# A change to a kernel

A Trainium2 kernel in raw Bass. Each change is traced through the code before it is run; then its result is given, and at the end why.

## The inputs

From the reference program:

~~~python
D_MODEL = 1024
BATCH = 1
SEQ = 512
DEPTH = 2
DEC_BATCH = 8
DEC_SEQ = 8
PAST_LEN = 512
PAGE_SIZE = 128
N_A_LAYERS = DEPTH // 2
N_B_LAYERS = DEPTH - N_A_LAYERS
HGRN_EXPAND = 128
H_A = D_MODEL // HGRN_EXPAND
DK_A = HGRN_EXPAND
DV_A = D_MODEL // H_A
CHUNK_A = 64
H_B = 16
HD_B = D_MODEL // H_B
Q_BLOCK = 128
D_FF = 4 * D_MODEL
EPS = 1e-6
SB_BIAS_INIT = -6.0
kernel_name = 'yoco_hgrn2_stickbreaking_decoder_step'
_drawn_inputs = setup_inputs
def setup_inputs(seed: int = 0) -> dict:
    key = jax.random.key(seed)
    ks = jax.random.split(key, 24)
    f32 = jnp.float32
    n_pages = PAST_LEN // PAGE_SIZE
    n_used = DEC_BATCH * n_pages
    n_pool = n_used + max(n_used // 4, 1)
    nrm = jax.random.normal
    page_table = jax.random.permutation(ks[0], n_pool)[:n_used].reshape(DEC_BATCH, n_pages).astype(jnp.int32)
    return {
        'x_prompt': nrm(ks[1], (BATCH, SEQ, D_MODEL), f32),
        'x_sample': nrm(ks[2], (DEC_BATCH, DEC_SEQ, D_MODEL), f32),
        'state_hgrn': 0.5 * nrm(ks[3], (N_A_LAYERS, DEC_BATCH, H_A, DK_A, DV_A), f32),
        'cache_k': nrm(ks[4], (n_pool, PAGE_SIZE, H_B, HD_B), f32),
        'cache_v': nrm(ks[5], (n_pool, PAGE_SIZE, H_B, HD_B), f32),
        'page_table': page_table,
        'lb_logits': 0.5 * nrm(ks[6], (N_A_LAYERS + 1, D_MODEL), f32),
        'w_in_a': nrm(ks[7], (N_A_LAYERS, D_MODEL, 4 * D_MODEL), f32) * D_MODEL ** -0.5,
        'g_onorm_a': 1.0 + 0.02 * nrm(ks[8], (N_A_LAYERS, D_MODEL), f32),
        'w_out_a': nrm(ks[9], (N_A_LAYERS, D_MODEL, D_MODEL), f32) * D_MODEL ** -0.5,
        'w_kv': nrm(ks[10], (D_MODEL, 2 * D_MODEL), f32) * D_MODEL ** -0.5,
        'g_kv': 1.0 + 0.02 * nrm(ks[11], (D_MODEL,), f32),
        'w_q_b': nrm(ks[12], (N_B_LAYERS, D_MODEL, D_MODEL), f32) * D_MODEL ** -0.5,
        'w_out_b': nrm(ks[13], (N_B_LAYERS, D_MODEL, D_MODEL), f32) * D_MODEL ** -0.5,
        'sb_bias': SB_BIAS_INIT + 0.1 * nrm(ks[19], (N_B_LAYERS, H_B), f32),
        'w_up': nrm(ks[14], (DEPTH, D_MODEL, D_FF), f32) * D_MODEL ** -0.5,
        'w_down': nrm(ks[15], (DEPTH, D_FF, D_MODEL), f32) * D_FF ** -0.5,
        'g_mix': 1.0 + 0.02 * nrm(ks[16], (DEPTH, D_MODEL), f32),
        'g_mlp': 1.0 + 0.02 * nrm(ks[17], (DEPTH, D_MODEL), f32),
        'g_final': 1.0 + 0.02 * nrm(ks[18], (D_MODEL,), f32),
    }
def setup_inputs(seed=0):
    import zlib
    import numpy as np
    out = dict(_drawn_inputs(seed))
    spreads = {}
    factors = {'g_onorm_a': 15.601,
     'g_kv': 21.85,
     'sb_bias': 64.0,
     'g_final': 24.414,
     'g_mlp': 4.853,
     'w_q_b': 8.0,
     'w_out_b': 8.0}
    for name, (base, spread) in spreads.items():
        noise = np.random.default_rng([zlib.crc32(name.encode()), seed]).standard_normal(out[name].shape)
        drawn = base * np.exp(spread * noise) if base else spread * noise
        out[name] = __import__('jax').numpy.asarray(drawn.astype(out[name].dtype))
    for name, factor in factors.items():
        out[name] = (out[name] * factor).astype(out[name].dtype)
    return out
~~~

## The kernel

This version passes the check below. Parts that the changes do not touch are left out, as marked.

~~~python
from contextlib import ExitStack
import concourse.bass as bass
from concourse import mybir
from concourse.alu_op_type import AluOpType as ALU
ACT = mybir.ActivationFunctionType
F32 = mybir.dt.float32
F32R = mybir.dt.float32r
U32 = mybir.dt.uint32
I32 = mybir.dt.int32
P = 128
DM = 1024
NB = DM // P
SEQ = 512
NSEQ = 8
NEW = 8
SMP = NSEQ * NEW
T = SEQ + SMP
HALF = T // 2
CH = 128
NCH = SEQ // CH
H_B = 16
HD = DM // H_B
NPAIR = H_B // 2
# ... lines 24 to 39 left out
    def __init__(self, sem, base=0, i=0, per=0):
        self.sem, self.base, self.i, self.per, self.k = sem, base, i, per, 0
# ... lines 42 to 49 left out
def yoco_step(nc, x_prompt, x_sample, state_hgrn, cache_k, cache_v, page_table, lb_logits, w_in_a,
# ... lines 51 to 53 left out
    with ctx:
# ... lines 55 to 71 left out
        ident = sb("ident", [P, P])
# ... lines 73 to 92 left out
        hT = sb("hT", [P, NB, T])
        wraw0, whi0, wlo0 = sb("wraw0", [P, 8, 256]), sb("whi0", [P, 8, 256], F32R), sb("wlo0", [P, 8, 256], F32R)
# ... lines 95 to 101 left out
        xb_hi = sb("xb_hi", [P, NB, T], F32R)
        xb_lo = sb("xb_lo", [P, NB, T], F32R)
# ... lines 104 to 134 left out
        (uh1, Am1, KT, zbS, tlS, RS, pastO, newE, newO, QB, Oc, kvn, zbN, tlN, qnew, bias_neg) = arena(
            xa_at, [("uh1", [P, 1280], F32R), ("Am1", [P, 1280], F32), ("KT", [P, NPAIR, 2, P], F32),
                    ("zbS", [P, 512], F32), ("tlS", [P, 512], F32), ("RS", [P, 512], F32), ("pastO", [P, NPAIR, SMP], F32),
                    ("newE", [P, NPAIR, SMP], F32), ("newO", [P, NPAIR, SMP], F32), ("QB", [P, NPAIR, 4 * NEW], F32),
                    ("Oc", [P, P], F32), ("kvn", [P, 2, P], F32), ("zbN", [SMP, 2, SMP], F32),
                    ("tlN", [P, 2, SMP], F32), ("qnew", [P, 2, SMP], F32), ("bias_neg", [P, 2, P], F32)])
# ... lines 141 to 150 left out
        acc = [ps(f"acc{s}", [P, 2, 512]) for s in range(2)]
        pL = ps("pL", [P, 2, 512])
# ... lines 153 to 155 left out
        TB, ZB = acc[1][:, 0, :], acc[1][:, 1, :]
# ... lines 157 to 161 left out
        def sem(name):
            return ctx.enter_context(nc.semaphore(name))
        raw_landed = [sem(f"raw_landed{s}") for s in range(2)]
        hi_done = sem("hi_done")
        lo_done = sem("lo_done")
        unit_done = sem("unit_done")
        acc_free = [sem(f"acc_free{a}") for a in range(2)]
# ... lines 169 to 207 left out
        kv_hi, kv_lo, kv_done, kv_free, kv_stored = (sem(n) for n in ("kv_hi", "kv_lo", "kv_done", "kv_free", "kv_stored"))
        B_full, R_full, N_free, AV_full, AV_free = (sem(n) for n in ("B_full", "R_full", "N_free", "AV_full", "AV_free"))
        B_free = [sem(f"B_free{b}") for b in range(2)]
        k_hi, q_hi, q_new, kq_lo, soft, sp_done, u_hi, u_lo, la_done, a_done = (sem(n) for n in (
            "k_hi", "q_hi", "q_new", "kq_lo", "soft", "sp_done", "u_hi", "u_lo", "la_done", "a_done"))
        n_dve, n_act, n_pe = sem("n_dve"), sem("n_act"), sem("n_pe")
        row_chain, qb_zero, QB_ready = sem("row_chain"), sem("qb_zero"), sem("QB_ready")
        kp_landed = [sem(f"kp_landed{n}") for n in range(2)]
        vp_landed = sem("vp_landed")
# ... lines 217 to 223 stand in the diff
        U_Q = U_MLP0 + 2 * FCH * NB
        U_OB = U_Q + NB
        U_MLP1 = U_OB + NB
        U_END = U_MLP1 + 2 * FCH * NB
        X_F, X_N0, X_HG, X_N1 = 0, 2 * NB, 3 * NB, 4 * NB
        X_HID0 = 5 * NB
        X_Q = X_HID0 + FCH * NB
        X_KV = X_Q + NB
        X_OB = X_KV + NB
        X_N3 = X_OB + NB
        X_HID1 = X_N3 + NB
        n_norm = {"mlp0": 0, "mix1": 1, "mlp1": 2, "final": 3}
        n_app = {"first": 0, "mix0": 2, "mlp0": 3, "q": 4, "kv": 5, "mlp1": 6}
# ... lines 237 to 246 left out
        def accv(a):
            return acc[a][:, :, 0:HALF]
# ... lines 249 to 254 left out
        def _(sp):
            def panel(s, Pn, halves, first=False):
                if not first:
                    sp.wait_ge(lo_done, Pn - 1)
                for dst, src in halves:
                    sp.dma_start(dst, src).then_inc(raw_landed[s], 16)
# ... lines 261 to 313 left out
            def kv_store(j):
                sp.wait_ge(B_free[0], 4 * j + 1)
                sp.dma_start(k_out[:, :, bass.ds(j * P, P)], kr[:]).then_inc(kv_stored, 16)
                sp.wait_ge(B_free[1], 4 * j + 1)
                sp.dma_start(v_out[:, :, bass.ds(j * P, P)], vr[:]).then_inc(kv_stored, 16)
                sp.wait_ge(N_free, j + 1)
                sp.dma_start(k_sample.rearrange("s n h d -> (s n) (h d)")[:, bass.ds(j * P, P)], kvn[0:SMP, 0, :]
                             ).then_inc(kv_stored, 16)
                sp.dma_start(v_sample.rearrange("s n h d -> (s n) (h d)")[:, bass.ds(j * P, P)], kvn[0:SMP, 1, :]
                             ).then_inc(kv_stored, 16)
            def ob_weights(a):
                wait(sp, kv_lo, 2 * NPAIR + a - 1)
                if a:
                    sp.wait_ge(raw_landed[0], 8 * U_OB + 16)
# ... lines 328 to 339 left out
            sp.wait_ge(lo_done, U_OB // 2 - 1)
# ... lines 341 to 344 left out
            sp.wait_ge(lo_done, U_OB // 2)
# ... lines 346 to 351 left out
            sp.wait_ge(unit_done, U_OB)
# ... lines 353 to 379 left out
            sp.wait_ge(kv_stored, 64 * NPAIR)
            sp.wait_ge(state_stored, 32 * NB)
        @block.gpsimd
        def _(pool):
            chain = Count(pool_chain)
            def link(ins):
                pool.wait_ge(pool_chain, chain.inc(ins))
# ... lines 387 to 402 left out
            def split_low_panel(s, Pn):
                pool.wait_ge(hi_done, Pn)
                for k in range(0, 8, 2):
                    ins = pool.tensor_tensor(wlo[s][:, k:k + 2, :], wraw[s][:, k:k + 2, :],
# ... lines 407 to 445 left out
            def split_low_unit(a):
                cols = slice(a * P, (a + 1) * P)
                for k in range(0, 8, 4):
                    ins = pool.tensor_tensor(wlo0[:, k:k + 4, cols], wraw0[:, k:k + 4, cols],
# ... lines 450 to 478 left out
        def _(act):
# ... lines 480 to 702 left out
            def mlp(Ub, Hb, Xh):
                def hidden(c):
                    with act.Fori(0, 2) as i:
                        for s in range(2):
                            for a in range(2):
                                n = Hb + NB * c + 4 * i + 2 * s + a
                                act.wait_ge(acc_free[a], Ub // 2 + 8 * c + 2 * i + s + 2)
# ... lines 710 to 723 left out
            def kv_blocks(m0, m1):
                for m in range(m0, m1):
                    act.wait_ge(unit_done, U_Q)
                    act.activation(xb_hi[:, m, :], hT[:, m, :], ACT.Copy, scale=gT[:, GKV + m:GKV + m + 1]).then_inc(n_hi, 1)
# ... lines 728 to 737 left out
            def kv_split(j, a):
# ... lines 739 to 741 left out
                act.activation(whi0[:, :, cols], wraw0[:, :, cols], ACT.Copy).then_inc(kv_hi, 1)
            def ob_split(a):
                cols = slice(a * P, (a + 1) * P)
                act.wait_ge(raw_landed[0], 8 * U_OB + 16 * a + 16)
                act.wait_ge(kv_done, 2 * NPAIR + a - 1)
                act.activation(whi0[:, :, cols], wraw0[:, :, cols], ACT.Copy).then_inc(hi_done if a else kv_hi, 1)
            def ob_high(m):
                act.wait_ge(AV_free, m + 1)
                act.activation(xb_hi[:, m, 0:SEQ], attn_o[:, m, 0:SEQ], ACT.Copy).then_inc(ao_hi, 1)
# ... lines 751 to 774 left out
            def new_factor(j):
                act.wait_ge(n_dve, 6 * j + 5)
                for hh in range(2):
                    rows = slice(64 * hh, 64 * hh + 64)
                    act.activation(newE[rows, bass.ds(j, 1), :].rearrange("p a t -> p (a t)"),
                                   ZB[rows, P + SMP * hh:P + SMP * hh + SMP], ACT.Exp, scale=-1.0).then_inc(n_act, 1)
            def new_weights(j):
                act.wait_ge(n_dve, 6 * j + 5)
                act.activation(AN[0:SMP], zbN[:], ACT.Exp).then_inc(n_act, 1)
            def softplus(j, n):
                g, hh = divmod(n, 2)
                act.wait_ge(B_free[hh], 4 * j + 2 + g)
                wait(act, u_lo, 6 * j + n - 3)
                soft3(Am[hh][:, GCOL[g]:GCOL[g] + GW[g]], tl[n % 4][:, 0:GW[g]], 18 * j + 3 * n, soft)
            def u_high(j, n):
                g, hh = divmod(n, 2)
                act.wait_ge(sp_done, 6 * j + n + 1)
                wait(act, R_full, 7 * j)
                act.activation(uh[hh][:, GCOL[g]:GCOL[g] + GW[g]], tl[n % 4][:, 0:GW[g]], ACT.Copy).then_inc(u_hi, 1)
            def weights(j, n):
                g, hh = divmod(n, 2)
                Av = Am[hh][:, GCOL[g]:GCOL[g] + GW[g]]
                act.wait_ge(la_done, 6 * j + n + 1)
                act.activation(Av, Av, ACT.Exp).then_inc(a_done, 1)
# ... lines 799 to 805 left out
            def pair(j, weights_in):
# ... lines 807 to 811 left out
                softplus(j, 2)
                new_factor(j)
                u_high(j, 0)
                new_weights(j)
                softplus(j, 3)
                u_high(j, 1)
                u_high(j, 2)
                weights_in(0)
                u_high(j, 3)
                t_copy(j + 1, 4)
                softplus(j, 4)
                t_copy(j + 1, 6)
                softplus(j, 5)
                past_soft(j + 1)
                u_high(j, 4)
                weights(j, 0)
                weights(j, 1)
                weights(j, 2)
                u_high(j, 5)
                k_high(j + 1)
                past_weights(j + 1)
                weights(j, 3)
                weights(j, 4)
                weights_in(1)
                q_new_rows(j + 1)
                weights(j, 5)
# ... lines 838 to 865 stand in the diff
                act.activation(xb_hi[:, :, SEQ:T], attn_o[:, :, SEQ:T], ACT.Copy).then_inc(os_hi, 1)
                ob_high(NB - 1)
            act.wait_ge(unit_done, U_OB - 2)
            for a in range(2):
                kv_split(0, a)
            t_copy(0, 0)
            t_copy(0, 2)
# ... lines 873 to 882 left out
            with act.Fori(1, NPAIR - 2) as j:
                pair(j, lambda a: kv_split(j + 2, a))
            pair(NPAIR - 2, ob_split)
            last_pair(NPAIR - 1)
            act.wait_ge(kv_stored, 64 * NPAIR)
            last_and_norm(U_OB // 2, U_OB, n_norm["mlp1"], n_app["mlp1"], GMLP1)
            mlp(U_MLP1, FCH * NB, X_HID1)
            def last_blocks(m0, m1):
                call, ready = n_norm["final"], h_block(U_END - NB)
                for m in range(m0, m1):
                    ready(m)
                    act.activation(nrm[:, m, :], hT[:, m, :], ACT.Square).then_inc(n_sq, 1)
# ... lines 895 to 897 left out
            def half_square(side, m):
                act.wait_ge(half_added, 2 * side + m - MB + 1)
                act.activation(nrm[:, m, Y_SIDE[side]], hT[:, m, Y_SIDE[side]], ACT.Square).then_inc(half_sq, 1)
# ... lines 901 to 938 left out
        def _(dve):
# ... lines 940 to 944 left out
            dve.memset(eps_t[:], EPS).then_inc(acc_free[0], 1)
            dve.memset(x_ss[:], 1.0).then_inc(dve_const, 1)
            dve.memset(Amat[:], 0.0).then_inc(acc_free[1], 1)
# ... lines 948 to 951 left out
            dve.tensor_copy(hT[:, :, SEQ:T], pM[:].rearrange("p (m t) -> p m t", t=SMP)).then_inc(xT_read, 1)
# ... lines 953 to 968 left out
            def first_low(hf, m0, m1):
                cols = slice(*F_COLS[hf])
                for m in range(m0, m1):
                    dve.wait_ge(n_hi, NB * hf + m + 1)
# ... lines 973 to 994 left out
            for q in range(2):
                ks = slice(4 * q, 4 * q + 4)
                dve.tensor_tensor(wlo0[:, ks, P:2 * P], wraw0[:, ks, P:2 * P], whi0[:, ks, P:2 * P].bitcast(F32), ALU.subtract
                                  ).then_inc(first_lo if q == 0 else lo_done, 1)
            def panel_low(s, Pn):
                dve.wait_ge(hi_done, Pn)
                dve.tensor_tensor(wlo[s][:], wraw[s][:], whi[s][:].bitcast(F32), ALU.subtract).then_inc(lo_done, 1)
            dve.wait_ge(x_rs_done, 2)
            for c in range(NCH + 1):
                dve.tensor_scalar(diag[:, c, :], ident[:], x_rs[:, c:c + 1], None, ALU.mult).then_inc(diag_done, 1)
# ... lines 1005 to 1009 left out
            def lower_bounds():
                dve.wait_ge(lbs_act, 1)
                dve.tensor_tensor(small[:, 0:NB], small[:, 2 * NB:3 * NB], small[:, 3 * NB:4 * NB], ALU.add).then_inc(lbs, 1)
# ... lines 1013 to 1019 left out
            def add_square(call, m):
# ... lines 1021 to 1023 left out
                dve.tensor_tensor(nrm[:, 0, :], nrm[:, 0, :], nrm[:, m, :], ALU.add).then_inc(n_tot, 1)
            def first_gate(dst, a, n, unit):
                dve.wait_ge(unit_done, unit)
                if unit == 1:
                    for hf, (c0, c1) in enumerate(F_COLS):
                        last = dve.tensor_tensor(dst[:, c0:c1], acc[a][:, hf, 0:c1 - c0], rstd[:, c0:c1], ALU.mult)
                    last.then_inc(acc_free[a], 1)
                else:
                    dve.tensor_tensor(t2v(dst), accv(a), t2v(rstd), ALU.mult).then_inc(acc_free[a], 1)
                dve.wait_ge(acc_free[a], (unit - 1) // 2 + 2)
# ... lines 1034 to 1108 left out
            def states(p):
                dve.wait_ge(lev_up, 21 * p + 21)
                dve.wait_ge(L_full, 14 * p + 11)
                for n in range(NCH):
# ... lines 1113 to 1117 left out
                    ins = dve.scalar_tensor_tensor(out=S[:, n, :], in0=S[:, n - 1, :], scalar=tot[-1][:, n:n + 1], in1=kv,
                                                   op0=ALU.mult, op1=ALU.add)
                    ins.then_inc(s_chain if n < NCH - 1 else L_free[0], 1)
            def sample_states(p):
                dve.wait_ge(sn_scaled, p + 1)
                for n in range(2):
                    dve.wait_ge(L_full, 14 * p + 12 + n)
                    dve.tensor_tensor(Sn[:, 4 * n:4 * n + 4, :], Sn[:, 4 * n:4 * n + 4, :],
                                      pL[:, 1 - n, :].rearrange("p (s v) -> p s v", v=P), ALU.add).then_inc(L_free[1 - n], 1)
# ... lines 1127 to 1137 left out
            def out_partial(m):
                hv = hT[:, m, :].rearrange(tok2, a=2)
                dve.wait_ge(part_full, m + 1)
                dve.tensor_tensor(hv, hv, accv(m), ALU.add).then_inc(part_added, 1)
            def last_head_out():
# ... lines 1143 to 1148 left out
                dve.tensor_tensor(oh[:, 0:HALF], t2[:, 0:HALF], rstd[:, 0:HALF], ALU.mult).then_inc(tail_out, 1)
# ... lines 1150 to 1156 left out
                dve.tensor_tensor(oh[:, HALF:T], t2[:, HALF:T], rstd[:, HALF:T], ALU.mult).then_inc(tail_out, 1)
# ... lines 1158 to 1240 left out
            dve.tensor_copy(rstd[:, 0:SEQ], pL[:, 0, :]).then_inc(rs0_read, 1)
            dve.tensor_copy(rstd[:, SEQ:T], pL[:, 1, 0:SMP]).then_inc(rs0_read, 1)
# ... lines 1243 to 1267 left out
            def add_to_h(Ub):
                with dve.Fori(0, 4) as i:
                    for a in range(2):
                        hv = hT[:, bass.ds(2 * i + a, 1), :].rearrange("p o (a b) -> p (o a) b", a=2)
                        dve.wait_ge(unit_done, Ub + 2 * i + a + 1)
                        dve.tensor_tensor(hv, hv, accv(a), ALU.add).then_inc(acc_free[a], 1)
            def add_to_h_last(Ub, call, app=None, g=None):
                for m in range(NB):
                    hv = hT[:, m, :].rearrange(tok2, a=2)
# ... lines 1277 to 1295 stand in the diff
                        scaled_low(app, g, m - 1, xa_hi, xa_lo)
                    if m > 1:
                        add_square(call, m - 1)
                if g is not None:
                    scaled_low(app, g, NB - 1, xa_hi, xa_lo)
                add_square(call, NB - 1)
            add_to_h_last(U_OUT, n_norm["mlp0"], n_app["mlp0"], GMLP0)
            def mlp(Ub, Hb, call, hid_hi_t, hid_lo_t, next_norm, next_app=None, next_g=None):
                def hidden(c):
                    with dve.Fori(0, 4) as i:
                        for a in range(2):
                            n = Hb + NB * c + 2 * i + a
                            hb = bass.ds(2 * i + a, 1)
                            dve.wait_ge(unit_done, Ub + 16 * c + 2 * i + a + 1)
                            dve.wait_ge(sqr_done, n + 1)
                            dve.scalar_tensor_tensor(out=t2v(relu_t[a]), in0=accv(a), scalar=0.0, in1=t2v(rstd), op0=ALU.max,
                                                     op1=ALU.mult).then_inc(acc_free[a], 1)
# ... lines 1313 to 1315 left out
                with dve.Fori(0, FCH - 1) as c:
                    hidden(c)
                    add_to_h(Ub + 16 * c + 8)
# ... lines 1319 to 1324 left out
            dve.tensor_reduce(row_bias[:], bias_m[:], mybir.AxisListType.X, ALU.add).then_inc(row_chain, 1)
# ... lines 1326 to 1331 left out
            for m in range(NB):
                dve.wait_ge(unit_done, U_Q + m + 1)
                dve.tensor_tensor(qT[:, m, :].rearrange(tok2, a=2), accv(m % 2), t2v(rstd), ALU.mult).then_inc(acc_free[m % 2], 1)
# ... lines 1335 to 1350 left out
            def kv_copy(j, a):
# ... lines 1352 to 1356 left out
                dve.tensor_tensor((kf, vf)[a][:, 0:T].rearrange(tok2, a=2), accv(0), t2v(rstd), ALU.mult).then_inc(kv_free, 1)
# ... lines 1358 to 1365 left out
            def k_rows(j):
                wait(dve, kv_stored, 64 * j)
                dve.wait_ge(B_full, 8 * j + 1)
                dve.tensor_copy(kr[:], pL[:, 0, :].rearrange("p (c f) -> p c f", f=P)).then_inc(B_free[0], 1)
            def v_rows(j):
                wait(dve, AV_full, j)
                dve.wait_ge(B_full, 8 * j + 2)
                dve.tensor_copy(vr[:], pL[:, 1, :].rearrange("p (c f) -> p c f", f=P)).then_inc(B_free[1], 1)
            def new_rows(j):
                dve.wait_ge(R_full, 7 * j + 1)
                wait(dve, n_pe, 2 * j)
                dve.tensor_copy(kvn[0:SMP], pM[0:SMP, 0:2 * P].rearrange("p (n f) -> p n f", f=P)).then_inc(N_free, 1)
            def new_logits(j):
                dve.wait_ge(R_full, 7 * j + 1)
                wait(dve, n_pe, 2 * j)
                dve.scalar_tensor_tensor(out=zbN[:], in0=pM[0:SMP, 2 * P:3 * P].rearrange("p (h t) -> p h t", t=SMP),
                                         scalar=SCALE, in1=neg_s[:].rearrange("p (a t) -> p a t", a=1).to_broadcast(
                                             [SMP, 2, SMP]), op0=ALU.mult, op1=ALU.add).then_inc(n_dve, 1)
                dve.wait_ge(n_dve, 6 * j + 1)
                for hh in range(2):
                    ins = dve.tensor_scalar(zbN[:, hh, :], zbN[:, hh, :], bias_h[0:SMP, bass.ds(2 * j + hh, 1)], None, ALU.add)
                    ins.then_inc(n_dve, 1)
            def new_sp(j):
                dve.wait_ge(n_dve, 6 * j + 3)
                dve.wait_ge(n_act, 6 * j + 3)
                dve.scalar_tensor_tensor(out=tlN[0:SMP], in0=zbN[:], scalar=0.0, in1=tlN[0:SMP], op0=ALU.max, op1=ALU.add
                                         ).then_inc(n_dve, 1)
            def new_sub(j):
                dve.wait_ge(n_pe, 2 * j + 1)
                dve.tensor_tensor(zbN[:], zbN[:], ZB[0:SMP, 0:P].rearrange("p (h t) -> p h t", t=SMP), ALU.subtract
                                  ).then_inc(n_dve, 1)
            def new_out(j):
                dve.wait_ge(n_pe, 2 * j + 2)
                for hh in range(2):
                    rows = slice(64 * hh, 64 * hh + 64)
                    ins = dve.tensor_copy(newO[rows, bass.ds(j, 1), :].rearrange("p a t -> p (a t)"),
                                          ZB[rows, 2 * P + SMP * hh:2 * P + SMP * hh + SMP])
                ins.then_inc(n_dve, 1)
            def logits_in(j, n):
                g, hh = divmod(n, 2)
                dve.wait_ge(B_full, 8 * j + n + 3)
                wait(dve, AV_full, j)
                if g == 0:
                    dve.wait_ge(bias_ready, j + 1)
                nd = len(GROUPS[g])
                c0, c1, c2 = GCOL[g], GCOL[g] + nd * P, GCOL[g] + GW[g]
                dve.scalar_tensor_tensor(out=Am[hh][:, c0:c1].rearrange("p (b t) -> p b t", t=P),
                                         in0=pL[:, hh, 0:nd * P].rearrange("p (b t) -> p b t", t=P), scalar=SCALE,
                                         in1=bias_neg[:, hh:hh + 1, :].to_broadcast([P, nd, P]), op0=ALU.mult, op1=ALU.add)
                dve.tensor_scalar(Am[hh][:, c1:c2], pL[:, hh, nd * P:GW[g]], SCALE, bias_h[:, bass.ds(2 * j + hh, 1)],
                                  ALU.mult, ALU.add).then_inc(B_free[hh], 1)
            def sp_add(j, n):
                g, hh = divmod(n, 2)
                tv = tl[n % 4][:, 0:GW[g]]
                dve.wait_ge(soft, 18 * j + 3 * n + 3)
                dve.wait_ge(B_free[hh], 4 * j + 2 + g)
                dve.scalar_tensor_tensor(out=tv, in0=Am[hh][:, GCOL[g]:GCOL[g] + GW[g]], scalar=0.0, in1=tv, op0=ALU.max,
                                         op1=ALU.add).then_inc(sp_done, 1)
            def u_low(j, n):
                g, hh = divmod(n, 2)
                cols = slice(GCOL[g], GCOL[g] + GW[g])
                dve.wait_ge(u_hi, 6 * j + n + 1)
                dve.wait_ge(sp_done, 6 * j + n + 1)
                dve.tensor_tensor(ul[hh][:, cols], tl[n % 4][:, 0:GW[g]], uh[hh][:, cols].bitcast(F32), ALU.subtract
                                  ).then_inc(u_lo, 1)
            def minus_later(j, n):
                g, hh = divmod(n, 2)
                Av = Am[hh][:, GCOL[g]:GCOL[g] + GW[g]]
                dve.wait_ge(R_full, 7 * j + n + 2)
                dve.tensor_tensor(Av, Av, pM[:, 0:GW[g]], ALU.subtract).then_inc(la_done, 1)
# ... lines 1436 to 1440 left out
            def past_logits(s):
                dve.wait_ge(zS_full, 2 * s + 2)
                wait(dve, zS_act, 4 * s)
                dve.tensor_scalar(zbS[:], ZB, SCALE, row_bias[:, 0:1], ALU.mult, ALU.add).then_inc(zS_dve, 1)
# ... lines 1445 to 1449 left out
            def past_later(s):
                wait(dve, O_full, s)
                dve.wait_ge(zS_dve, 4 * s + 2)
                dve.tensor_tensor_scan(RS[:, ::-1], ones[:, 0:1].to_broadcast([P, 512]), tlS[:, ::-1],
                                       0.0, ALU.mult, ALU.add).then_inc(zS_dve, 1)
                dve.wait_ge(zS_dve, 4 * s + 3)
                dve.tensor_tensor(zbS[:], zbS[:], RS[:], ALU.subtract).then_inc(zS_dve, 1)
            def past_AT(s):
                dve.wait_ge(AT_full, s + 1)
                dve.tensor_copy(AT[:], TB).then_inc(AT_done, 1)
            def past_out_even(s):
                dve.wait_ge(O_full, s + 1)
                wait(dve, fin_full, s)
                dve.tensor_scalar(Oc[:], ZB[:, 0:P], even_odd[:, 0:1], None, ALU.mult).then_inc(O_dve, 1)
            def past_out_odd(s):
                dve.wait_ge(O_full, s + 1)
                dve.wait_ge(O_dve, 2 * s + 1)
                dve.scalar_tensor_tensor(out=Oc[:], in0=ZB[:, P:2 * P], scalar=even_odd[:, 1:2], in1=Oc[:], op0=ALU.mult,
                                         op1=ALU.add).then_inc(O_dve, 1)
            def past_store(s):
                dve.wait_ge(fin_full, s + 1)
                for hh in range(2):
                    rows = slice(64 * hh, 64 * hh + 64)
                    dve.tensor_copy(pastO[rows, :, bass.ds(NEW * s, NEW)],
                                    ZB[rows, 2 * P:3 * P].rearrange("p (j c) -> p j c", c=2 * NEW)[:, :, hh * NEW:(hh + 1) * NEW]
                                    ).then_inc(fin_free, 1)
            def attn_out(j):
                dve.wait_ge(AV_full, j + 1)
                dve.wait_ge(kq_lo, 2 * j + 2)
# ... lines 1479 to 1484 stand in the diff
                v_rows(j)
                new_rows(j)
                if first:
                    k_low(0)
                    q_low(0)
                    past_out_even(0)
                new_logits(j)
                if first:
                    past_out_odd(0)
                logits_in(j, 0)
                t_copy(j + 1, 1)
                logits_in(j, 1)
                past_store(j)
                new_sp(j)
                logits_in(j, 2)
                sp_add(j, 0)
                new_sub(j)
                queries(j + 1)
                t_copy(j + 1, 3)
                logits_in(j, 3)
                sp_add(j, 1)
                sp_add(j, 2)
                u_low(j, 0)
                new_out(j)
                kv_copy(j + 1, 0)
                sp_add(j, 3)
                u_low(j, 1)
                logits_in(j, 4)
                minus_later(j, 0)
                t_copy(j + 1, 5)
                logits_in(j, 5)
                t_copy(j + 1, 7)
                minus_later(j, 1)
                u_low(j, 2)
                past_logits(j + 1)
                u_low(j, 3)
                sp_add(j, 4)
                minus_later(j, 2)
                sp_add(j, 5)
                past_sp(j + 1)
                u_low(j, 4)
                minus_later(j, 3)
                past_later(j + 1)
                u_low(j, 5)
                minus_later(j, 4)
                past_AT(j + 1)
                k_low(j + 1)
                minus_later(j, 5)
                kv_copy(j + 1, 1)
# ... lines 1534 to 1587 stand in the diff
                dve.wait_ge(os_hi, 1)
                dve.tensor_tensor(xb_lo[:, :, SEQ:T], attn_o[:, :, SEQ:T], xb_hi[:, :, SEQ:T].bitcast(F32), ALU.subtract
# ... lines 1590 to 1595 stand in the diff
            dve.memset(kf[:, T:SEQ + P], 0.0)
            dve.memset(kvn[SMP:P], 0.0)
            dve.memset(tlN[SMP:P], 0.0)
            t_copy(0, 3)
            dve.wait_ge(qb_zero, 1)
            queries(0)
            t_copy(0, 5)
            t_copy(0, 7)
# ... lines 1604 to 1610 left out
            with dve.Fori(1, NPAIR - 1) as j:
                pair(j, False)
            last_pair(NPAIR - 1)
            add_to_h_last(U_OB, n_norm["mlp1"], n_app["mlp1"], GMLP1)
            mlp(U_MLP1, FCH * NB, n_norm["mlp1"], xb_hi, xb_lo, None)
            def rows_out(m):
                dve.wait_ge(yT_full, m + 1)
                dve.tensor_copy(y_rows[:, 0:NCH, m * P:(m + 1) * P], pL[:, m % 2, :].rearrange("p (c f) -> p c f", f=P))
                dve.tensor_copy(y_rows[:, NCH, m * P:(m + 1) * P], (pM, pO)[m % 2][:, 0:P]).then_inc(yT_read, 1)
            for m in range(MB):
# ... lines 1621 to 1625 left out
                dve.wait_ge(unit_done, U_END - NB + m + 1)
                dve.tensor_tensor(hv, hv, accv(m % 2), ALU.add).then_inc(acc_free[m % 2], 1)
            def half_add(side, m):
                cols = Y_SIDE[side]
                dve.wait_ge(half_done, 2 * side + m - MB + 1)
                dve.tensor_tensor(hT[:, m, cols], hT[:, m, cols], acc[m % 2][:, side, 0:HALF], ALU.add).then_inc(half_added, 1)
# ... lines 1632 to 1647 left out
            dve.tensor_tensor(nrm[:, 0, 2 * P:T], nrm[:, 0, 2 * P:T], nrm[:, MB, 2 * P:T], ALU.add).then_inc(n_tot, 1)
# ... lines 1649 to 1659 left out
        def _(pe):
            def unit(s, a, Pn, x_hi, x_lo, Xb):
                unit_part(s, a, Pn, x_hi, x_lo, Xb, 0, 8)
            def unit_part(s, a, Pn, x_hi, x_lo, Xb, k0, k1):
                if k0 == 0:
                    pe.wait_ge(acc_free[a], Pn + 1)
# ... lines 1666 to 1672 left out
                if k1 == 8:
                    last.then_inc(unit_done, 1)
            def panel(s, Pn, x_hi, x_lo, Xb):
                pe.wait_ge(lo_done, Pn + 1)
                for a in range(2):
                    unit(s, a, Pn, x_hi, x_lo, Xb)
# ... lines 1679 to 1703 left out
            def first_half(hf, k0, k1):
                c0, c1 = F_COLS[hf]
                for k in range(k0, k1):
                    pe.wait_ge(x_ready, NB * hf + k + 1)
# ... lines 1708 to 1711 left out
                if (hf, k1) == (1, 8):
                    last.then_inc(unit_done, 1)
            pe.wait_ge(acc_free[0], 1)
# ... lines 1715 to 1731 left out
            def values_T(p):
                bank_free(0, p)
                pe.wait_ge(acc_free[0], 2 * p + 3)
# ... lines 1735 to 1858 left out
            def out_slice(m, k, halves, first, last, ready):
                s, a = divmod(m, 2)
                pe.wait_ge(x_ready, ready)
                for n, (w, x) in enumerate(((whi, xb_hi), (whi, xb_lo), (wlo, xb_hi))):
                    for hf, dst in halves:
                        ins = pe.matmul(dst, w[s][:, k, a * P:(a + 1) * P], x[:, k, hf * HALF:(hf + 1) * HALF],
                                        start=(first and n == 0), stop=(last and n == 2))
                return ins
# ... lines 1867 to 1872 left out
            def out_fill(n0, n1):
                for n in range(n0, n1):
# ... lines 1875 to 1884 left out
                    ins = out_slice(m, k, acc_halves(m % 2), k == 0, k == (NB - 1 if m > 1 else NB - 2), X_HG + k + 1)
# ... lines 1886 to 1942 left out
            def keys_transposed(j):
                wait(pe, B_free[0], 4 * j)
# ... lines 1945 to 1948 left out
            def values_transposed(j):
                wait(pe, B_free[1], 4 * j)
                wait(pe, la_done, 6 * j)
                pe.wait_ge(q_new, 2 * j + 2)
                pe.wait_ge(kv_free, 2 * j + 2)
                for c in range(NCH):
                    last = pe.transpose(pL[:, 1, c * P:(c + 1) * P], vf[:, c * P:(c + 1) * P], ident[:])
                last.then_inc(B_full, 1)
# ... lines 1957 to 1961 left out
            def logits(j, g):
                for hh in range(2):
                    pe.wait_ge(B_free[hh], 4 * j + 1 + g)
                if g == 0:
                    pe.wait_ge(kq_lo, 2 * j + 2)
                for kb, c0 in GROUPS[g]:
                    w = SEQ - kb * P
                    for m, (k, q) in enumerate(((khi, qhi), (khi, qlo), (klo, qhi))):
                        for hh in range(2):
                            rows = slice(64 * hh, 64 * hh + 64)
                            last = pe.matmul(pL[:, hh, c0:c0 + w], k[rows, kb * P:(kb + 1) * P], q[rows, kb * P:SEQ],
                                             start=(m == 0), stop=(m == 2))
                            if kb == GROUPS[g][-1][0] and m == 2:
                                last.then_inc(B_full, 1)
            def later_sums(j, n):
                g, hh = divmod(n, 2)
                wait(pe, la_done, 6 * j + n)
                if n == 0:
                    pe.wait_ge(N_free, j + 1)
                    pe.wait_ge(n_dve, 6 * j + 1)
                pe.wait_ge(u_lo, 6 * j + n + 1)
                for kb, c0 in GROUPS[g]:
                    for k2 in range(kb, NCH):
                        w = SEQ - k2 * P
                        c = c0 + (k2 - kb) * P
                        for u in (uh[hh], ul[hh]):
                            last = pe.matmul(pM[:, c:c + w], (tri_r if k2 == kb else ones_r)[:],
                                             u[:, UOFF[k2]:UOFF[k2] + w], start=(k2 == kb and u is uh[hh]),
                                             stop=(k2 == NCH - 1 and u is ul[hh]))
                last.then_inc(R_full, 1)
            def weighted(j):
                wait(pe, AV_free, j)
                pe.wait_ge(a_done, 6 * j + 6)
                pe.wait_ge(B_free[1], 4 * j + 1)
# ... lines 1996 to 2002 left out
            def new_sums(j):
                pe.wait_ge(fin_free, 2 * j + 2)
                pe.wait_ge(n_dve, 6 * j + 4)
                tn = tlN[:].rearrange("p h t -> p (h t)")
                pe.matmul(ZB[:, 0:P], tri_r[:].bitcast(F32), tn, start=True, stop=True)
                pe.matmul(ZB[:, P:2 * P], ones[:], tn, start=True, stop=True).then_inc(n_pe, 1)
            def new_values(j):
                pe.wait_ge(n_act, 6 * j + 6)
                pe.wait_ge(N_free, j + 1)
                pe.matmul(ZB[:, 2 * P:3 * P], kvn[:, 1, :], AN[:].rearrange("p h t -> p (h t)"), start=True, stop=True
                          ).then_inc(n_pe, 1)
# ... lines 2014 to 2055 left out
            def past_finish(s):
                pe.wait_ge(O_dve, 2 * s + 2)
                pe.transpose(ZB[:, 2 * P:3 * P], Oc[:], ident[:]).then_inc(fin_full, 1)
            def pair(j, first):
# ... lines 2060 to 2085 left out
                later_sums(j, 0)
# ... lines 2087 to 2090 left out
                later_sums(j, 1)
                past_logits(j + 1, 1)
                later_sums(j, 2)
                fill(9, 12)
                later_sums(j, 3)
                fill(12, 15)
                later_sums(j, 4)
                fill(15, 16)
                past_transposed(j + 1)
                later_sums(j, 5)
                past_values(j + 1)
                weighted(j)
            def ob_prompt_part(u, k):
                pe.wait_ge(x_ready, X_OB + k + 1)
                if k == 0:
                    pe.wait_ge(*((lo_done, U_OB // 2 + 1) if u else (kv_lo, 2 * NPAIR + 1)))
                    pe.wait_ge(kv_free, 2 * NPAIR)
                for n, (w, x) in enumerate(((whi0, xb_hi), (whi0, xb_lo), (wlo0, xb_hi))):
                    last = pe.matmul(acc[0][:, u, :], w[:, k, u * P:(u + 1) * P], x[:, k, 0:SEQ], start=(k == 0 and n == 0),
# ... lines 2110 to 2158 stand in the diff
            t_fill(0, 0)
            t_fill(0, 1)
            kv_fill(0, 2, 3)
            t_fill(0, 2)
            t_fill(0, 3)
            kv_fill(0, 3, 6)
            past_logits(0, 0)
            t_fill(0, 4)
            t_fill(0, 5)
            kv_fill(0, 6, 7)
            t_fill(0, 6)
            t_fill(0, 7)
            kv_fill(0, 7, 8)
            past_logits(0, 1)
            kv_fill(0, 8, 16)
            past_transposed(0)
            pair(0, True)
# ... lines 2176 to 2182 stand in the diff
                pe.wait_ge(hg_done, m + 1)
                wait(pe, yT_read, m - 1)
                for c, (t0, t1) in enumerate(TOK):
                    out = pL[:, m % 2, c * P:(c + 1) * P] if c < NCH else (pM, pO)[m % 2][:, 0:P]
                    last = pe.transpose(out, hg[:, m % 2, t0:t1], ident[:])
                last.then_inc(yT_full, 1)
            def half_unit(side, m, Pn, X0, k0, k1):
                for k in range(k0, k1):
                    pe.wait_ge(x_ready, X0 + k + 1)
                    for n, (w, x) in enumerate(((whi, xb_hi), (whi, xb_lo), (wlo, xb_hi))):
                        last = pe.matmul(acc[m % 2][:, side, 0:HALF], w[1][:, k, m % 2 * P:(m % 2 + 1) * P],
# ... lines 2194 to 2196 left out
            def half_rows(side, m):
# ... lines 2198 to 2203 left out
                for c in range(*Y_TOK[side]):
                    t0, t1 = TOK[c]
                    last = pe.transpose(Y_BANK[c][:, (m - MB) * P:(m - MB + 1) * P], hg[:, m % 2, t0:t1], ident[:])
# ... lines 2207 to 2220 left out
            def last_down(P0, X0):
                for m in range(MB):
                    s, a = m // 2 % 2, m % 2
                    if a == 0:
                        pe.wait_ge(lo_done, P0 + m // 2 + 1)
# ... lines 2226 to 2230 left out
                pe.wait_ge(lo_done, Pn + 1)
                pe.wait_ge(acc_free[0], Pn + 1)
                half_unit(0, MB, Pn, X0, 0, 8)
                pe.wait_ge(acc_free[1], Pn + 1)
# ... lines 2235 to 2269 left out
~~~

## The check

Each version is built for the chip and then run in the instruction-level simulator with its race detector on. The run must end, and the outputs must be finite and agree with the reference within bounds. A version can fail by a data race, a semaphore race, a deadlock, NaN or inf, wrong values, a read of memory that it has not written, or a refusal by the build. The simulator fills memory that was never written with NaN and refuses most reads of bytes that still belong to an earlier tile. The race detector takes semaphore waits and drains, with what follows from them, as order. Queue order serves between TensorE's matmuls and transposes, except in the row-tile case below; on another engine it does not order a compute instruction's write after an earlier compute instruction's read, whatever the distance. It also counts as data races, when nothing orders them, two engines on one PSUM bank and 32-partition quadrant, reads included; two matmuls from different row tiles of one tiling mode into one bank and quadrant; and two Pool instructions in which different Q7 cores both read or both write the same 16 partitions, the cores being counted from each operand's start partition. A wait on an engine's compute instruction covers its earlier compute instructions. Most reads of SBUF or PSUM bytes last written under another tensor's name are refused, padding included.

## Change 1, to the kernel above

~~~diff
--- before.py
+++ after.py
@@ -217,7 +217,8 @@
         T_full, Ta_free, Td_free = sem("T_full"), sem("Ta_free"), sem("Td_free")
         zS_full, zS_dve, zS_act, AT_full, AT_done, O_full, O_dve, fin_full, fin_free = (sem(n) for n in (
             "zS_full", "zS_dve", "zS_act", "AT_full", "AT_done", "O_full", "O_dve", "fin_full", "fin_free"))
-        os_sum, os_lo, os_hi, ob_prompt = sem("os_sum"), sem("os_lo"), sem("os_hi"), sem("ob_prompt")
+        os_sum, os_lo, os_hi, ob_prompt, os_full, os_rows = (sem(n) for n in ("os_sum", "os_lo", "os_hi", "ob_prompt",
+                                                                              "os_full", "os_rows"))
         ao_hi = sem("ao_hi")
         block = ctx.enter_context(nc.Block())
         U_IN, U_OUT, U_MLP0 = 0, 4 * NB, 5 * NB
@@ -838,28 +839,29 @@
                 q_high(j + 1)
             def last_pair(j):
                 act.wait_ge(kv_done, 2 * NPAIR)
-                for m in range(NB - 1):
+                for m in range(NB - 2):
                     ob_high(m)
                 new_soft(j)
                 softplus(j, 0)
                 softplus(j, 1)
+                u_high(j, 0)
                 softplus(j, 2)
-                u_high(j, 0)
                 u_high(j, 1)
-                new_factor(j)
                 softplus(j, 3)
+                softplus(j, 4)
                 u_high(j, 2)
-                softplus(j, 4)
-                new_weights(j)
                 u_high(j, 3)
                 softplus(j, 5)
+                weights(j, 0)
                 u_high(j, 4)
-                weights(j, 0)
+                new_factor(j)
+                new_weights(j)
+                u_high(j, 5)
                 weights(j, 1)
-                u_high(j, 5)
+                ob_high(NB - 2)
                 weights(j, 2)
+                weights(j, 3)
                 wsplit(1, U_OB // 2 + 1, U_OB // 4 + 1)
-                weights(j, 3)
                 weights(j, 4)
                 weights(j, 5)
                 act.wait_ge(os_sum, 2)
@@ -1277,19 +1279,20 @@
                     if (Ub, m) == (U_OB, 0):
                         dve.wait_ge(unit_done, Ub + 1)
                         dve.tensor_tensor(hT[:, 0, 0:SEQ], hT[:, 0, 0:SEQ], acc[0][:, 0, :], ALU.add)
-                        dve.tensor_tensor(hT[:, 0, SEQ:T], hT[:, 0, SEQ:T], TB[:, 0:SMP], ALU.add)
                     elif (Ub, m) == (U_OB, 1):
                         dve.wait_ge(ob_prompt, 1)
-                        dve.tensor_tensor(hT[:, 1, 0:SEQ], hT[:, 1, 0:SEQ], acc[0][:, 1, :], ALU.add).then_inc(acc_free[0], 1)
+                        dve.tensor_tensor(hT[:, 1, 0:SEQ], hT[:, 1, 0:SEQ], acc[0][:, 1, :], ALU.add)
                         dve.wait_ge(unit_done, Ub + 2)
-                        dve.tensor_tensor(hT[:, 1, SEQ:T], hT[:, 1, SEQ:T], ZB[:, 0:SMP], ALU.add).then_inc(acc_free[1], 1)
+                        for u in range(2):
+                            dve.tensor_tensor(hT[:, u, SEQ:T], hT[:, u, SEQ:T], ZB[:, u * P:u * P + SMP], ALU.add
+                                              ).then_inc(acc_free[u], 1)
                     elif (Ub, m) == (U_OUT, 1):
                         dve.wait_ge(unit_done, Ub + 2)
                         dve.tensor_tensor(hT[:, 1, 0:HALF], hT[:, 1, 0:HALF], pO[:, 0:HALF], ALU.add)
                         dve.tensor_tensor(hT[:, 1, HALF:T], hT[:, 1, HALF:T], pM[:, 0:HALF], ALU.add).then_inc(acc_free[1], 1)
                         panel_low(0, U_OUT // 2 + 2)
                     else:
-                        res = pL[:, :, 0:HALF] if (Ub, m) == (U_OUT, 0) else accv(m % 2)
+                        res = pL[:, :, 0:HALF] if (Ub, m) in ((U_OUT, 0), (U_OB, 2)) else accv(m % 2)
                         dve.wait_ge(unit_done, Ub + m + 1)
                         dve.tensor_tensor(hv, hv, res, ALU.add).then_inc(acc_free[m % 2], 1)
                     if m and g is not None:
@@ -1479,6 +1482,8 @@
                 dve.wait_ge(q_hi, j + 1)
                 dve.tensor_copy(attn_o[:, bass.ds(j, 1), 0:SEQ].rearrange("p a t -> p (a t)"), pO[:]).then_inc(AV_free, 1)
             def pair(j, first):
+                if not first:
+                    attn_out(j - 1)
                 k_rows(j)
                 if first:
                     past_AT(0)
@@ -1534,54 +1539,54 @@
                 past_out_even(j + 1)
                 past_out_odd(j + 1)
                 q_low(j + 1)
-                attn_out(j)
             def ob_low(m):
                 dve.wait_ge(ao_hi, m + 1)
                 dve.tensor_tensor(xb_lo[:, m, 0:SEQ], attn_o[:, m, 0:SEQ], xb_hi[:, m, 0:SEQ].bitcast(F32), ALU.subtract
                                   ).then_inc(x_ready, 1)
             def last_pair(j):
+                ob_low(0)
+                ob_low(1)
                 k_rows(j)
                 v_rows(j)
                 new_rows(j)
                 new_logits(j)
-                past_store(j)
                 logits_in(j, 0)
                 logits_in(j, 1)
-                ob_low(0)
-                ob_low(1)
+                ob_low(2)
+                new_sp(j)
+                ob_low(3)
+                sp_add(j, 0)
                 logits_in(j, 2)
-                sp_add(j, 0)
-                new_sp(j)
                 logits_in(j, 3)
-                ob_low(2)
-                new_sub(j)
                 sp_add(j, 1)
-                ob_low(3)
+                attn_out(j - 1)
+                past_store(j)
                 logits_in(j, 4)
                 u_low(j, 0)
+                u_low(j, 1)
+                logits_in(j, 5)
+                minus_later(j, 0)
                 sp_add(j, 2)
-                logits_in(j, 5)
-                u_low(j, 1)
-                minus_later(j, 0)
                 sp_add(j, 3)
                 ob_low(4)
+                minus_later(j, 1)
                 u_low(j, 2)
+                u_low(j, 3)
                 sp_add(j, 4)
-                minus_later(j, 1)
-                ob_low(5)
-                u_low(j, 3)
+                new_sub(j)
                 minus_later(j, 2)
                 sp_add(j, 5)
                 u_low(j, 4)
                 minus_later(j, 3)
+                u_low(j, 5)
+                ob_low(5)
+                new_out(j)
+                minus_later(j, 4)
+                ob_low(6)
                 dve.wait_ge(fin_free, 2 * NSEQ)
                 dve.wait_ge(n_act, 6 * NPAIR - 1)
                 dve.tensor_tensor(pastO[:], pastO[:], newE[:], ALU.mult).then_inc(os_sum, 1)
-                u_low(j, 5)
-                minus_later(j, 4)
-                ob_low(6)
                 minus_later(j, 5)
-                new_out(j)
                 dve.wait_ge(os_sum, 1)
                 dve.wait_ge(n_dve, 6 * NPAIR)
                 dve.tensor_tensor(attn_o[:, :, SEQ:T], pastO[:], newO[:], ALU.add).then_inc(os_sum, 1)
@@ -1590,6 +1595,8 @@
                                   ).then_inc(os_lo, 1)
                 attn_out(j)
                 ob_low(7)
+                dve.wait_ge(os_full, 1)
+                dve.tensor_copy(kvn[0:SMP].rearrange("p n f -> p (n f)"), TB[0:SMP, 0:2 * P]).then_inc(os_rows, 1)
             t_copy(0, 1)
             dve.memset(QB[:], 0.0).then_inc(qb_zero, 1)
             dve.memset(qnew[:], 0.0).then_inc(qb_zero, 1)
@@ -2110,49 +2117,53 @@
                                      stop=(k == 7 and n == 2))
                 if k == 7:
                     last.then_inc(ob_prompt if u else unit_done, 1)
-            def ob_sample_part(u):
+            def ob_samples():
                 pe.wait_ge(os_lo, 1)
                 for k in range(NB):
-                    for n, (w, x) in enumerate(((whi0, xb_hi), (whi0, xb_lo), (wlo0, xb_hi))):
-                        last = pe.matmul((TB, ZB)[u][:, 0:SMP], w[:, k, u * P:(u + 1) * P], x[:, k, SEQ:T],
-                                         start=(k == 0 and n == 0), stop=(k == 7 and n == 2))
-                if u:
-                    last.then_inc(unit_done, 1)
+                    for n, (x, w) in enumerate(((xb_hi, whi0), (xb_lo, whi0), (xb_hi, wlo0))):
+                        last = pe.matmul(TB[0:SMP, 0:2 * P], x[:, k, SEQ:T], w[:, k, :], start=(k == 0 and n == 0),
+                                         stop=(k == 7 and n == 2))
+                last.then_inc(os_full, 1)
+            def ob_samples_back():
+                pe.wait_ge(os_rows, 1)
+                for u in range(2):
+                    last = pe.transpose(ZB[:, u * P:(u + 1) * P], kvn[:, u, :], ident[:])
+                last.then_inc(unit_done, 1)
             def last_pair(j):
                 keys_transposed(j)
+                values_transposed(j)
                 past_finish(j)
-                values_transposed(j)
                 new_rows(j)
+                ob_prompt_part(0, 0)
                 logits(j, 0)
+                ob_prompt_part(1, 0)
+                ob_prompt_part(0, 1)
                 logits(j, 1)
-                ob_prompt_part(0, 0)
-                ob_prompt_part(1, 0)
-                new_sums(j)
-                logits(j, 2)
-                ob_prompt_part(0, 1)
                 ob_prompt_part(1, 1)
                 ob_prompt_part(0, 2)
-                later_sums(j, 0)
+                logits(j, 2)
                 ob_prompt_part(1, 2)
                 ob_prompt_part(0, 3)
+                later_sums(j, 0)
+                new_sums(j)
+                later_sums(j, 1)
                 ob_prompt_part(1, 3)
-                later_sums(j, 1)
-                new_values(j)
                 ob_prompt_part(0, 4)
                 later_sums(j, 2)
                 ob_prompt_part(1, 4)
                 later_sums(j, 3)
+                new_values(j)
+                later_sums(j, 4)
                 ob_prompt_part(0, 5)
-                later_sums(j, 4)
+                later_sums(j, 5)
                 ob_prompt_part(1, 5)
-                later_sums(j, 5)
                 ob_prompt_part(0, 6)
                 ob_prompt_part(1, 6)
                 weighted(j)
-                ob_sample_part(0)
+                ob_samples()
                 ob_prompt_part(0, 7)
                 ob_prompt_part(1, 7)
-                ob_sample_part(1)
+                ob_samples_back()
             pe.wait_ge(acc_free[0], U_OB // 2 + 1)
             kv_fill(0, 0, 2)
             pe.wait_ge(acc_free[1], U_OB // 2 + 1)
@@ -2176,7 +2187,13 @@
             with pe.Fori(1, NPAIR - 1) as j:
                 pair(j, False)
             last_pair(NPAIR - 1)
-            panel(1, U_OB // 2 + 1, xb_hi, xb_lo, X_OB)
+            pe.wait_ge(lo_done, U_OB // 2 + 2)
+            for hh in range(2):
+                pe.wait_ge(B_free[hh], 4 * NPAIR)
+            for k in range(NB):
+                ins = out_slice(2, k, [(hf, pL[:, hf, 0:HALF]) for hf in range(2)], k == 0, k == NB - 1, X_OB + k + 1)
+            ins.then_inc(unit_done, 1)
+            unit(1, 1, U_OB // 2 + 1, xb_hi, xb_lo, X_OB)
             for s in range(2):
                 panel(s, U_OB // 2 + 2 + s, xb_hi, xb_lo, X_OB)
             def rows_transposed(m):
~~~

### Trace

1. Hunks in order.
 - Semaphores os_full and os_rows are added.
 - ACT last_pair is reordered. ob_high(6) moves to after weights(j,1), and new_factor and new_weights move later.
 - DVE add_to_h_last at U_OB: both sample adds now sit at m=1 and read ZB[:, u*P:u*P+64]. Block m=2 reads pL.
 - DVE pair: attn_out(j-1) moves to the head of the next pair, and in last_pair to after sp_add(j,1).
 - DVE last_pair is reordered. Its tail waits os_full and copies TB[0:64,0:256] into kvn[0:SMP].
 - PE: ob_samples makes token-major rows in TB, and ob_samples_back transposes kvn into ZB. last_pair is reordered.
 - PE: unit m=2 goes to pL after B_free >= 32, and m=3 stays in acc[1].

2. attn_out. Pair 0 skips it, pairs 1..6 run attn_out(0..5), and last_pair runs 6 and 7, so each index runs once. ACT's early ob_high loop is range(6), which needs AV_free at most 6, and attn_out(5) supplies that at the head of pair 6. ob_high(6) needs 7, which comes mid last_pair. Could weighted(7) overwrite pO before attn_out(6) reads it? `wait(pe, AV_free, j)` with j=7 holds it.

3. Could the new order deadlock in pair 7?
 - DVE starts with ob_low(0) and ob_low(1), which need ao_hi 2. ACT gives that before anything of pair 7 beyond kv_done 16.
 - PE transposes keys and values and writes the new rows. ob_prompt_part(0,0) needs x_ready X_OB+1, which ob_low(0) has given. logits(7,0) needs B_free 29 on both sides, from k_rows and v_rows.
 - logits_in(0) and (1) give B_free 30, which logits(7,1) needs. ob_prompt_part(0,2) needs ob_low(2), which DVE issues before logits_in(2). logits(7,2) needs 31, from logits_in(2) and (3).

4. The middle of pair 7.
 - u_low(0) needs u_hi 43. ACT's u_high(0) follows softplus 0 and 1, which need only logits_in 0 and 1 and earlier u_lo values.
 - softplus(4) waits u_lo 43, after u_low(0). softplus(5) waits 44, after u_low(1). Neither u_low depends on those softplus calls.
 - later_sums(0) follows ob_prompt_part(0,3), and ob_low(3) precedes sp_add(0). new_sums needs fin_free 16 (past_store) and n_dve 46 (new_sp); both stand earlier on DVE.
 - later_sums(1) needs la_done 43 and u_lo 44, both available. new_sub needs n_pe 15, from new_sums.

5. The end of pair 7.
 - new_factor needs n_dve 47 (new_sub), placed before minus_later(2). ACT's u_high(4) before it needs sp_done 47, from sp_add(4).
 - new_values needs n_act 48, given by new_weights. new_out needs n_pe 16, and PE issues new_values before later_sums(4). ob_low(6) needs ao_hi 7 after weights(1), with la_done 44 already given.
 - minus_later(5) needs later_sums(5), behind ob_prompt_part(0,5), and ob_low(5) is earlier. os_sum 2, os_hi, os_lo, weighted, attn_out(7), ob_high(7) and ob_low(7) then chain forward. ob_samples needs only os_lo. No cycle is found in the printed waits.

6. PSUM banks. ZB passes serially: past_store to new_sums by fin_free, to new_sub by n_pe, to new_factor by n_dve 47, to new_values by n_act 48, to new_out by n_pe 16. ob_samples_back follows os_rows, which DVE raises after new_out. TB is read on DVE only after os_full, and later PE writes to acc[1] need the acc_free[1] raised at m=1. TB's earlier user past_AT(7) ended in pair 6. The Trainium skill's PSUM page makes bank and quadrant the unit of collision, and TB and ZB are separate 2 KiB banks.

7. Matmul shapes. Stationary x[:, k, SEQ:T] is [128,64] and moving w[:, k, :] is [128,256], out [64,256], 1 KiB in one bank, F32R operands as before. Both halves of whi0/wlo0 are covered by kv_lo and lo_done waits in ob_prompt_part(0,0) and (1,0). The transposes read all 128 rows of kvn. Rows 64..127 come from `dve.memset(kvn[SMP:P], 0.0)`, so there is no NaN. Column u*P+t then holds token t, matching the add.

8. pL for m=2. B_free rises by four per pair per side, so 32 comes after logits_in(7,4) and (7,5); this frees both banks. unit_done runs U_OB+1 (prompt 0), +2 (back), +3 (pL), +4, and DVE waits the same numbers. acc_free[0] and [1] each still rise once for blocks 0 and 1 and once each for 2 and 3. hT[:,0] is complete before its acc_free[0] increment. h_block is left out, but the increment covers earlier DVE adds.

9. kvn is now written once more. Who still reads kvn? PE new_values reads kvn[:,1,:], and new_out's wait on n_pe 16 closes that. SP also reads it in kv_store(7): `sp.dma_start(k_sample..., kvn[0:SMP, 0, :])` and the v_sample twin, issued after N_free 8. Completion shows as kv_stored reaching 64*8 = 512.

10. Does the DVE copy wait for 512? DVE's waits on kv_stored are k_rows(j): 64*7 = 448 for the last pair, covering stores up to pair 6. This is how new_rows(j) is normally protected. No later line of DVE last_pair names kv_stored; the tail has only `dve.wait_ge(os_full, 1)`.

11. Is 512 carried indirectly? os_full comes from PE after os_lo, which comes from DVE after os_hi, from ACT. ACT's `act.wait_ge(kv_stored, 64 * NPAIR)` stands after last_pair, so os_hi precedes it. SP's own wait for 512 is at the end of its stream; the Trainium skill's DMA page says that the ordering a kernel author has is the completion semaphore. Parts of SP's middle (lines 328 to 379), weighted and wsplit are left out; a 512 wait there could close it, and none is printed.

12. Ranking. Waits, shapes and counts elsewhere close. The copy into kvn[0:SMP] and the pair-7 DMA reads of the same bytes have no printed order. The stores will probably have finished in time, so values would likely be right, but the detector counts order and not timing. The forecast is a data race on kvn in SBUF; a pass would rest on an unprinted wait.

Verdict before the run: it fails with a data race (chance of passing: 17 in 100).

### Result

The version failed with a data race.

~~~text
RaceCondition: Single-core race (core 0)
WRITE(kvn_151) without proper synchronization with prior op READ(kvn_151) that updates kv_stored to 496, but this WRITE only waited on kv_stored >= 448. The prior op is SDMA packets on HWDGE queue of SP (qSPDynamicHW) engines 0,1,2,3,4,5,6,7,8,9,10,11,12,13,14,15 (#234 on engine 0).
Prior Instruction I-1106 :  SP DMACopy wait:S[N_free]>=8 out=[dt.float32@out_6_dram_set+896:[[1024, 64], [1, 128]]] in=[dt.float32@kvn_151_set:[[256, 64], [1, 128]]] queue=qSPDynamicHW mode=Copy oob_is_err=True cce_op=AluOpType.bypass single_packet=False ant_dge_precooked=False  update:S[kv_stored]+=16
Current Instruction I-5106 : DVE TensorCopy wait:S[os_full]>=1 out=[dt.float32@kvn_151_set:[[256, 64], [1, 256]]] in=[dt.float32@acc1_set:[[1024, 64], [1, 256]]]  update:S[os_rows]++1
~~~

## Trying a fix

Steps 9 to 11 found this: I-5106, the copy into `kvn`, waits only on `os_full`, and DVE's latest count is 448, while `k_sample`'s store I-1106 brings `kv_stored` to 496. The later `v_sample` store reads the same rows, so the copy must wait for 512.

~~~diff
--- before.py
+++ after.py
@@ -1597,4 +1597,5 @@
                 ob_low(7)
                 dve.wait_ge(os_full, 1)
+                dve.wait_ge(kv_stored, 64 * NPAIR)
                 dve.tensor_copy(kvn[0:SMP].rearrange("p n f -> p (n f)"), TB[0:SMP, 0:2 * P]).then_inc(os_rows, 1)
             t_copy(0, 1)
~~~

The count 64 * 8 = 512 is reached only when all four stores of every pair have completed, so both reads of `kvn` precede the copy. The new risk is a deadlock if SP waited for this copy before `kv_store(7)`; the message shows I-1106 as prior, and its printed waits are given early in the pair. A second fault in the reordered parts could still stand behind this one. Chance of passing: 83 in 100.

The patched version passed the check.

The run confirms that one wait for 512 closes the race and brings no deadlock in the simulator; the patched version was not run on a chip. The patch cures the fault and keeps the whole change. It also orders the copy behind pair 7's `k_out` and `v_out` stores, which do not read `kvn` but share the semaphore. The same wait in PE's `ob_samples`, carried by `os_full`, would be another place; it was not run.

## Why change 1 failed

A new compute writer of a buffer that a DMA of SP still reads has to be ordered, by its own wait or through another engine's, after that DMA's full completion: the Trainium skill's DMA page makes the completion semaphore the ordering that a kernel author has. Before the change `new_rows(j)`, behind the wait in `k_rows(j)`, was the per-pair writer of `kvn[0:SMP]`, and no printed line of DVE's `last_pair` wrote those rows after `new_rows(7)`. On a chip nothing stops the copy from overwriting rows still being read, so k_sample or v_sample could be wrong; how likely is not run.

The trace in hindsight. The forecast was right. Steps 9 to 11 decided it, and they hold. Step 11 rested partly on left-out lines; the message settles that none of them ordered the k_sample store before the copy. The pass of the patched version shows that the check found no second fault in the reordered parts. The v_sample twin is not named by the message; it likely had the same fault, and the added wait covers it.

To carry over. When a change gives a staging buffer a new writer, list every DMA that still reads it and check that the writer is ordered, by its own wait or through another engine's, after the full completion of each. On a shared semaphore that takes a count that cannot be reached before all of them have completed; the count of the previous round is not enough.
